# Full-height contraction for the first gain broadcast, longer tensor-engine warm-up, and a reordered vector-engine sequence in the gate/up pass for the second seven-product unit

A Trainium2 kernel in raw Bass, reviewed for correctness before it was run.

## The reference

~~~python
import math
import jax, jax.numpy as jnp
from jax import lax
import numpy as np
D_MODEL = 1024
BATCH = 1
SEQ = 512
DEPTH = 2
N_MIXERS = 2
N_RET_LAYERS = (DEPTH + 1) // 2
N_DIFF_LAYERS = DEPTH // 2
RMS_EPS = 1e-6
RET_HEADS = 4
RET_DK = D_MODEL // RET_HEADS
RET_DV = 2 * RET_DK
RET_CHUNK = 128
ROPE_BASE = 10000.0
RET_IN = 2 * RET_HEADS * RET_DK + 2 * RET_HEADS * RET_DV
DIFF_HEADS = 8
DIFF_DH = D_MODEL // (2 * DIFF_HEADS)
DIFF_DV = 2 * DIFF_DH
DIFF_IN = 4 * DIFF_HEADS * DIFF_DH + DIFF_HEADS * DIFF_DV
Q_BLOCK = 128
NEG_BIG = -1e30
REL_BUCKETS = 32
REL_MAX_EXACT = REL_BUCKETS // 2
REL_MAX_DIST = 128
D_FF = -(-8 * D_MODEL // (3 * 256)) * 256
kernel_name = "hybrid_retention_diffattn_sandwich"
def rmsnorm(x, g):
    xf = x.astype(jnp.float32)
    y = xf * lax.rsqrt(jnp.mean(xf * xf, axis=-1, keepdims=True) + RMS_EPS)
    return (y * g.astype(jnp.float32)).astype(x.dtype)
def rms_unit(xf):
    return xf * lax.rsqrt(jnp.mean(xf * xf, axis=-1, keepdims=True) + RMS_EPS)
def rotary(x, pos):
    half = x.shape[-1] // 2
    inv = ROPE_BASE ** (-jnp.arange(half, dtype=jnp.float32) / half)
    ang = pos[:, None] * inv[None, :]
    cos, sin = jnp.cos(ang), jnp.sin(ang)
    x1, x2 = x[..., :half], x[..., half:]
    return jnp.concatenate([x1 * cos - x2 * sin, x1 * sin + x2 * cos], axis=-1)
def retention_mixer(h, w_in, w_out):
    B, S, _ = h.shape
    H, C = RET_HEADS, RET_CHUNK
    n_chunks = S // C
    proj = h @ w_in
    q, k, v, gate = jnp.split(
        proj, [H * RET_DK, 2 * H * RET_DK, 2 * H * RET_DK + H * RET_DV], axis=-1)
    pos = jnp.arange(S, dtype=jnp.float32)
    q = q.astype(jnp.float32).reshape(B, S, H, RET_DK).transpose(0, 2, 1, 3)
    k = k.astype(jnp.float32).reshape(B, S, H, RET_DK).transpose(0, 2, 1, 3)
    v = v.astype(jnp.float32).reshape(B, S, H, RET_DV).transpose(0, 2, 1, 3)
    q = rotary(q, pos)
    k = rotary(k, pos) * (RET_DK ** -0.5)
    log_gamma = jnp.log1p(-(2.0 ** (-5.0 - jnp.arange(H, dtype=jnp.float32))))
    idx = jnp.arange(C, dtype=jnp.float32)
    diff = idx[:, None] - idx[None, :]
    decay_mask = jnp.where(diff[None] >= 0,
                           jnp.exp(jnp.maximum(diff, 0.0)[None] * log_gamma[:, None, None]),
                           0.0)
    q_decay = jnp.exp((idx[None, :] + 1.0) * log_gamma[:, None])[None, :, :, None]
    k_decay = jnp.exp((C - 1.0 - idx[None, :]) * log_gamma[:, None])[None, :, :, None]
    chunk_decay = jnp.exp(C * log_gamma)[None, :, None, None]
    def to_chunks(t):
        return t.reshape(B, H, n_chunks, C, t.shape[-1]).transpose(2, 0, 1, 3, 4)
    def step(state, inp):
        qc, kc, vc = inp
        inner = jnp.einsum('bhnd,bhmd->bhnm', qc, kc) * decay_mask[None]
        out = jnp.einsum('bhnm,bhme->bhne', inner, vc)
        out = out + jnp.einsum('bhnd,bhde->bhne', qc, state) * q_decay
        state = state * chunk_decay + jnp.einsum('bhmd,bhme->bhde', kc * k_decay, vc)
        return state, out
    state0 = jnp.zeros((B, H, RET_DK, RET_DV), jnp.float32)
    _, ys = lax.scan(step, state0, (to_chunks(q), to_chunks(k), to_chunks(v)))
    y = ys.transpose(1, 0, 3, 2, 4).reshape(B, S, H, RET_DV)
    y = rms_unit(y).reshape(B, S, H * RET_DV)
    y = y * jax.nn.silu(gate.astype(jnp.float32))
    return y.astype(h.dtype) @ w_out
def t5_causal_bucket(rel):
    n = jnp.maximum(rel, 0)
    nf = jnp.maximum(n, 1).astype(jnp.float32)
    large = REL_MAX_EXACT + (jnp.log(nf / REL_MAX_EXACT)
                             / math.log(REL_MAX_DIST / REL_MAX_EXACT)
                             * (REL_BUCKETS - REL_MAX_EXACT)).astype(jnp.int32)
    large = jnp.minimum(large, REL_BUCKETS - 1)
    return jnp.where(n < REL_MAX_EXACT, n, large)
def diff_attention_mixer(h, w_in, w_out, lam, subln_g, rel_table, lambda_init):
    B, S, _ = h.shape
    H, d = DIFF_HEADS, DIFF_DH
    nb = S // Q_BLOCK
    proj = h @ w_in
    q, k, v = jnp.split(proj, [2 * H * d, 4 * H * d], axis=-1)
    q = q.reshape(B, S, H, 2, d).transpose(0, 2, 3, 1, 4) * (d ** -0.5)
    k = k.reshape(B, S, H, 2, d).transpose(0, 2, 3, 1, 4)
    v = v.reshape(B, S, H, DIFF_DV).transpose(0, 2, 1, 3)
    lamf = lam.astype(jnp.float32)
    lam_full = (jnp.exp(jnp.sum(lamf[0] * lamf[1])) - jnp.exp(jnp.sum(lamf[2] * lamf[3]))
                + lambda_init)
    q_blocks = q.reshape(B, H, 2, nb, Q_BLOCK, d).transpose(3, 0, 1, 2, 4, 5)
    k_pos = jnp.arange(S, dtype=jnp.int32)
    def block(args):
        qb, bi = args
        q_pos = bi * Q_BLOCK + jnp.arange(Q_BLOCK, dtype=jnp.int32)
        rel = q_pos[:, None] - k_pos[None, :]
        bias = rel_table[t5_causal_bucket(rel)].astype(jnp.float32).transpose(2, 0, 1)
        logits = jnp.einsum('bhiqd,bhikd->bhiqk', qb, k).astype(jnp.float32)
        logits = logits + bias[None, :, None]
        logits = jnp.where(rel[None, None, None] >= 0, logits, NEG_BIG)
        p = jax.nn.softmax(logits, axis=-1)
        attn = p[:, :, 0] - lam_full * p[:, :, 1]
        return jnp.einsum('bhqk,bhkd->bhqd', attn.astype(v.dtype), v)
    o = lax.map(block, (q_blocks, jnp.arange(nb, dtype=jnp.int32)))
    o = o.transpose(1, 2, 0, 3, 4).reshape(B, H, S, DIFF_DV)
    o = rmsnorm(o, subln_g) * (1.0 - lambda_init)
    o = o.transpose(0, 2, 1, 3).reshape(B, S, H * DIFF_DV)
    return o @ w_out
def swiglu(h, w_gate, w_up, w_down):
    return (jax.nn.silu(h @ w_gate) * (h @ w_up)) @ w_down
def setup_inputs(seed: int = 0) -> dict:
    key = jax.random.key(seed)
    ks = jax.random.split(key, 12)
    f32 = jnp.float32
    nrm = jax.random.normal
    return {
        "x": nrm(ks[0], (BATCH, SEQ, D_MODEL), f32),
        "norm_gains": 1.0 + 0.05 * nrm(ks[1], (DEPTH, 4, D_MODEL), f32),
        "ret_w_in": nrm(ks[2], (N_RET_LAYERS, D_MODEL, RET_IN), f32) * D_MODEL ** -0.5,
        "ret_w_out": nrm(ks[3], (N_RET_LAYERS, RET_HEADS * RET_DV, D_MODEL), f32)
                     * (RET_HEADS * RET_DV) ** -0.5,
        "diff_w_in": nrm(ks[4], (N_DIFF_LAYERS, D_MODEL, DIFF_IN), f32) * D_MODEL ** -0.5,
        "diff_w_out": nrm(ks[5], (N_DIFF_LAYERS, DIFF_HEADS * DIFF_DV, D_MODEL), f32)
                      * (DIFF_HEADS * DIFF_DV) ** -0.5,
        "diff_lambda": 0.1 * nrm(ks[6], (N_DIFF_LAYERS, 4, DIFF_DH), f32),
        "diff_subln": 1.0 + 0.05 * nrm(ks[7], (N_DIFF_LAYERS, DIFF_DV), f32),
        "rel_bias_table": 0.5 * nrm(ks[8], (REL_BUCKETS, DIFF_HEADS), f32),
        "ffn_w_gate": nrm(ks[9], (DEPTH, D_MODEL, D_FF), f32) * D_MODEL ** -0.5,
        "ffn_w_up": nrm(ks[10], (DEPTH, D_MODEL, D_FF), f32) * D_MODEL ** -0.5,
        "ffn_w_down": nrm(ks[11], (DEPTH, D_FF, D_MODEL), f32) * D_FF ** -0.5,
    }
def reference(x, norm_gains, ret_w_in, ret_w_out, diff_w_in, diff_w_out, diff_lambda,
              diff_subln, rel_bias_table, ffn_w_gate, ffn_w_up, ffn_w_down):
    for i in range(DEPTH):
        g = norm_gains[i]
        h = rmsnorm(x, g[0])
        j = i // N_MIXERS
        if i % N_MIXERS == 0:
            m = retention_mixer(h, ret_w_in[j], ret_w_out[j])
        else:
            lambda_init = 0.8 - 0.6 * math.exp(-0.3 * i)
            m = diff_attention_mixer(h, diff_w_in[j], diff_w_out[j], diff_lambda[j],
                                     diff_subln[j], rel_bias_table, lambda_init)
        x = x + rmsnorm(m, g[1])
        h = rmsnorm(x, g[2])
        x = x + rmsnorm(swiglu(h, ffn_w_gate[i], ffn_w_up[i], ffn_w_down[i]), g[3])
    return x
_drawn_inputs = setup_inputs
def setup_inputs(seed=0):
    import zlib
    import numpy as np
    out = dict(_drawn_inputs(seed))
    spreads = {}
    factors = {}
    for name, (base, spread) in spreads.items():
        noise = np.random.default_rng([zlib.crc32(name.encode()), seed]).standard_normal(out[name].shape)
        drawn = base * np.exp(spread * noise) if base else spread * noise
        out[name] = __import__('jax').numpy.asarray(drawn.astype(out[name].dtype))
    for name, factor in factors.items():
        out[name] = (out[name] * factor).astype(out[name].dtype)
    return out
~~~

## The kernel before

This version passed the check below.

Parts that the change does not touch are left out, as marked.

~~~python
from contextlib import ExitStack
import concourse.bass as bass
import numpy as np
from concourse import mybir
F32 = mybir.dt.float32
F32R = mybir.dt.float32r
BF16 = mybir.dt.bfloat16
ACT = mybir.ActivationFunctionType
ALU = mybir.AluOpType
AX_X = mybir.AxisListType.X
P = 128
S = 512
D = 1024
ST = S // P
KT = D // P
EPS = 1e-6
BANK = 512
RET_HEADS = 4
RET_DK = D // RET_HEADS
RET_DV = 2 * RET_DK
DIFF_HEADS = 8
DIFF_DH = D // (2 * DIFF_HEADS)
DIFF_DV = 2 * DIFF_DH
GROUP = 2
GROUPS = DIFF_HEADS // GROUP
LAMBDA_INIT = 0.8 - 0.6 * float(np.exp(-0.3))
BUCKETS = 32
MASKED = 1e30
D_FF = -(-8 * D // (3 * 256)) * 256
FT = D_FF // P
UNIT = 2048
HALF = UNIT // 2
PACKED = S + 384 + P + 256
RET_OFF = {3: 0, 2: 512, 0: 896, 1: 1024}
OFF = {1: 0, 3: 256, 2: 768, 0: 1152}
KOFF = {0: 0, 1: S, 2: S + 384, 3: S + 384 + 256}
RET_UNITS = [(0, f) for f in ("B11", "B21", "Q", "K", "T1", "T2", "T3", "B22", "T4")] + [
    (h, f) for h in range(1, RET_HEADS) for f in ("Q", "K", "B11", "T1", "T2", "B21", "T3", "B22", "T4")]
RETO_U = len(RET_UNITS)
RETO_N = RET_HEADS * RET_DV // (2 * P) - 4
FFN_N = FT // 2
DOWN_N = FFN_N - 4
PLAIN = 1
GU_U = [RETO_U + RETO_N, 0]
DN_U = [GU_U[0] + 2 * PLAIN, 0]
DIFF_U = DN_U[0] + DOWN_N
DIFF_N = 4
DIFFO_U = DIFF_U + DIFF_N * GROUPS
DIFFO_N = KT // 2
GU_U[1] = DIFFO_U + DIFFO_N
DN_U[1] = GU_U[1] + 2 * PLAIN
CLOSERS = [(RETO_U, RETO_N), (DN_U[0], DOWN_N), (DIFFO_U, DIFFO_N), (DN_U[1], DOWN_N)]
CLOSER_BASE = [sum(n for _, n in CLOSERS[:c]) for c in range(4)]
PRIME = 2
# ... lines 55 to 59 left out
SEVEN = range(PLAIN, FFN_N)
BLOCKS = ("B11", "B12", "B22", "B21")
PRODUCTS = ("B11", "T2", "T1", "T3", "B21", "B22", "T4")
LEFT = {"B11": "A11", "T2": "S2", "T1": "S1", "T3": "S3", "B21": "A12", "B22": "S4", "T4": "A22"}
USED = Order((n, f) for n in SEVEN for f in PRODUCTS)
SUMS = Order([(PLAIN, f) for f in ("T1", "T2", "T3", "T4")] + [(n, f) for n in SEVEN[1:] for f in ("T1", "T2", "T4", "T3")])
HIGHS = Order([(PLAIN, f) for f in ("B11", "T2", "T1", "T3", "B21", "B22", "T4")]
              + [(n, f) for n in SEVEN[1:] for f in ("B11", "T1", "T2", "T3", "B21", "B22", "T4")])
LOWS = Order([(PLAIN, f) for f in ("B11", "T2", "T1", "T3", "B21", "B22", "T4")]
             + [(n, f) for n in SEVEN[1:] for f in ("B11", "T2", "T1", "T3", "B21", "B22", "T4")])
S_SUMS = Order((0, f) for f in ("A21", "A22", "S1", "A11", "S2", "A12", "S4", "S3"))
S_PARTS = Order((0, f) for f in ("S2", "S1", "S3", "S4"))
PIECE_LOADS = (7, 7, 8, 8, 7, 7)
DOWN = ("B11", "T1", "T2", "B21", "T3", "B22", "T4")
DOWN_USED = Order((0, f) for f in DOWN)
DOWN_SUMS = Order((0, f) for f in ("S1", "S2", "S3", "S4", "T1", "T3", "T2", "T4"))
DOWN_SPLIT = Order((0, x) for f in DOWN for x in (f, LEFT[f]))
DOWN_COPIED = Order((0, x) for x in (0, 1, 2, 3, "p1"))
DOWN_MIXED = Order((0, x) for x in ("u2", "u4", "c22", "r22", "r11", "c12", "r12", "c21", "r21"))
RET_LOADS = [(0, f) for f in ("B11", "B21", "Q", "K", "B12", "B22")] + [
    (h, f) for h in range(1, RET_HEADS) for f in ("Q", "K", "B11", "B12", "B22", "B21")]
RET_RAW = [dict(B11=0, B21=1, Q=2, K=3, B12=2, B22=3), dict(Q=0, K=2, B11=3, B12=1, B22=0, B21=2),
           dict(Q=3, K=1, B11=0, B12=2, B22=3, B21=1), dict(Q=0, K=2, B11=3, B12=1, B22=0, B21=2)]
RET_SUMS = Order([(0, f) for f in ("T1", "T3", "T2", "T4")]
                 + [(h, f) for h in range(1, RET_HEADS) for f in ("T1", "T2", "T4", "T3")])
RET_S_SUMS = Order((0, f) for f in ("S1", "S3", "S2", "S4"))
RET_S = Order((0, f) for f in ("S1", "S2", "S3", "S4"))
OUT = ("T3", "T2", "B11", "T1", "B21", "B22", "T4")
OUT_SLOT = dict(T3=0, T2=1, B11=2, T1=0, B21=1, B22=2, T4=0)
OUT_USED = Order((0, f) for f in OUT)
OUT_T_SUMS = Order((0, f) for f in ("T3", "T2", "T1", "T4"))
OUT_T_BASE = 4 * RET_HEADS
OUT_S_SUMS = Order((0, f) for f in ("S3", "S2", "S1", "S4"))
OUT_PARTS = Order((0, f) for f in ("T3", "S3", "S2", "T2", "B11", "A11", "S1", "T1", "B21", "A12", "B22", "S4", "T4", "A22"))
# ... lines 94 to 97 left out
def build(nc, A, out):
    bias_rows = nc.dram_tensor("bias_rows", (DIFF_HEADS, 640), F32, kind="Internal").ap()
    y_rows = nc.dram_tensor("y_rows", (P, RET_HEADS * RET_DV // P, S), F32, kind="Internal").ap()
    bias_tiles = nc.dram_tensor("bias_tiles", (DIFF_HEADS, P, S), F32, kind="Internal").ap()
    with ExitStack() as ctx:
        def sb(name, shape, dt=F32, within=ctx):
            return within.enter_context(nc.sbuf_tensor(name, shape, dt))
        def sem(name):
            return ctx.enter_context(nc.semaphore(name))
# ... lines 107 to 131 left out
        g_post = sb("g_post", [P, D])
        with ExitStack() as ret:
            with ExitStack() as sums:
                ret_early = sb("ret_early", [P, 4, HALF], within=sums)
            gated = sb("gated", [P, ST, RET_DV], within=ret)
            in_hi = sb("in_hi", [P, PACKED], F32R, ret)
            in_lo = sb("in_lo", [P, PACKED], F32R, ret)
            decay = sb("decay", [P, S], within=ret)
            qk_hi = sb("qk_hi", [P, 4, S], F32R, ret)
            qk_lo = sb("qk_lo", [P, 4, S], F32R, ret)
            rv_hi = sb("rv_hi", [P, ST, RET_DV], F32R, ret)
            s3_hi = sb("s3_hi", [P, HALF], F32R, ret)
            sb("under_spare_acts", [P, 2 * UNIT + 6 * HALF], within=ret)
            with ExitStack() as sums:
                rv_sum = sb("rv_sum", [P, ST, RET_DV], within=sums)
                s3_sum = sb("s3_sum", [P, HALF], within=sums)
            rv_lo = sb("rv_lo", [P, ST, RET_DV], F32R, ret)
            s3_lo = sb("s3_lo", [P, HALF], F32R, ret)
            ones = sb("ones", [1, P], F32R, ret)
            zeros = sb("zeros", [P, S], BF16, ret)
        with ExitStack() as ffn:
            hidden = sb("hidden", [P, FT, S], within=ffn)
            sil = sb("sil", [P, 2, S], within=ffn)
            spare_hi = sb("spare_hi", [P, UNIT], F32R, ffn)
            spare_lo = sb("spare_lo", [P, UNIT], F32R, ffn)
            act_hi = [sb(f"act_hi{i}", [P, 2, S], F32R, ffn) for i in range(3)]
            with ExitStack() as sums:
                act_sum = [sb(f"act_sum{i}", [P, 2, S], within=sums) for i in range(3)]
            act_lo = [sb(f"act_lo{i}", [P, 2, S], F32R, ffn) for i in range(3)]
            with ExitStack() as sums:
                down_sum = sb("down_sum", [P, 2, HALF], within=sums)
            t4_hi = sb("t4_hi", [P, HALF], F32R, ffn)
            t4_lo = sb("t4_lo", [P, HALF], F32R, ffn)
            mix = sb("mix", [P, 2, BANK], within=ffn)
        with ExitStack() as diff:
            oT = sb("oT", [P, KT, S], within=diff)
            q_hi = sb("q_hi", [P, GROUP, S], F32R, diff)
# ... lines 169 to 183 left out
        ps = ctx.enter_context(nc.psum_tensor("ps", [P, 8 * BANK], F32))
# ... lines 185 to 203 left out
        first_h_split = sem("first_h_split")
        zeros_made = sem("zeros_made")
        ones_made = sem("ones_made")
        g_spread = sem("g_spread")
        a_whole = sem("a_whole")
# ... lines 209 to 347 left out
        def two_rows(half, last=False):
            return bank(7 if last and half else v_bank[half]).rearrange("p (t j n) -> p t j n", t=2, j=GROUP)
        def first_gain(half):
            return qk_hi[0:1, half, :], qk_lo[0:1, half, :]
        def spread(src, n):
# ... lines 353 to 505 left out
        def _(sp):
# ... lines 507 to 672 left out
                load_qk(u + 2, g + 1)
                for j in range(GROUP):
                    sp.wait_ge(lg_made, 16 * g + 8 * j + 8)
                    bias_tile(2 * g + 2 + j, j)
            load_v(DIFFO_U - 2, GROUPS - 1)
            closing(2)
            gate_up(1)
            closing(3)
            for t in range(ST - 1):
                sp.wait_ge(x_added, 3 * ST + t + 1)
                sp.dma_start(out[0, t * P:(t + 1) * P, :], x[:, t, :]).then_inc(out_done, 16)
            for half in range(2):
                cols = slice(half * D // 2, (half + 1) * D // 2)
                sp.wait_ge(x_added, 4 * ST + half)
                sp.dma_start(out[0, S - P:S, cols], x[:, ST - 1, cols]).then_inc(out_done, 16)
            sp.wait_ge(out_done, 16 * (ST + 1))
        @block.gpsimd
        def _(pool):
            nc.gpsimd.memset(ones[:].bitcast(F32), 1.0).then_inc(ones_made, 1)
            nc.gpsimd.memset(expo[:], -0.5).then_inc(set_up, 1)
            nc.gpsimd.memset(eps[:], EPS).then_inc(set_up, 1)
            pool.wait_ge(set_up, 3)
            def rsqrt(mean_sq, ms_sem, ms_n, out_ap, done, cols):
                nc.gpsimd.tensor_tensor(out_ap, mean_sq, eps[:, 0:cols], ALU.add).then_inc(ms_sem, 1)
                pool.wait_ge(ms_sem, ms_n)
                nc.gpsimd.tensor_tensor(out_ap, out_ap, expo[:, 0:cols], ALU.pow).then_inc(done, 1)
            def pre(c, t):
                pool.wait_ge(pre_ssq, ST * c + t + 1)
                rsqrt(ssq[:, 4 + t:5 + t], pre_ms, ST * c + t + 1, rstd[:, 4 + t:5 + t], pre_rstd, 1)
            def post(c, t):
                pool.wait_ge(post_ssq, ST * c + t + 1)
                rsqrt(ssq[:, t:t + 1], post_ms, ST * c + t + 1, rstd[:, t:t + 1], post_rstd, 1)
            def boundary(c):
                post(c, 0)
                post(c, 1)
                if c == 3:
                    post(c, 2)
                    last = rstd[:, ST - 1:ST]
                    pool.wait_ge(post_ssq, 4 * ST)
                    nc.gpsimd.tensor_tensor(last, ssq[:, 12:13], eps[:, 0:1], ALU.add).then_inc(post_ms, 1)
                    pool.wait_ge(post_ssq, 4 * ST + 1)
                    pool.wait_ge(post_ms, 4 * ST)
                    nc.gpsimd.tensor_tensor(last, last, ssq[:, 3:4], ALU.add).then_inc(post_ms, 1)
                    pool.wait_ge(post_ms, 4 * ST + 1)
                    nc.gpsimd.tensor_tensor(last, last, expo[:, 0:1], ALU.pow).then_inc(post_rstd, 1)
                    return
                pre(c + 1, 0)
# ... lines 720 to 726 left out
            for h in range(RET_HEADS):
                pool.wait_ge(ret_ssq, ST * h + ST)
                rsqrt(ssq[:, 8:12], ret_ms, h + 1, rstd[:, 8:12], ret_rstd, ST)
            boundary(0)
            boundary(1)
            def scale_second(head, j):
                pool.wait_ge(lam_scaled, head + 1)
                for t in range(ST):
                    e1 = lg[j][:, 1, OFF[t]:OFF[t] + (t + 1) * P]
                    nc.gpsimd.tensor_tensor(e1, e1, stat[j][:, 20 + t:21 + t].to_broadcast([P, (t + 1) * P]),
                                            ALU.mult).then_inc(e1_scaled, 1)
            with pool.Fori(0, GROUPS - 1) as g:
                for j in range(GROUP):
                    scale_second(2 * g + j, j)
            scale_second(DIFF_HEADS - 2, 0)
            u = DIFFO_U + 1
            high, rest = weight_parts(u % 2)
            pool.wait_ge(w_hi_made, u + 1)
            pool.wait_ge(lg_made, 8 * (DIFF_HEADS - 1) + 2)
            nc.gpsimd.tensor_tensor(rest[:, HALF:UNIT], raw[u % 2][:, HALF:UNIT], high[:, HALF:UNIT].bitcast(F32),
                                    ALU.subtract).then_inc(pool_split, 1)
            scale_second(DIFF_HEADS - 1, 1)
# ... lines 749 to 751 left out
        def _(act):
# ... lines 753 to 757 left out
            nc.scalar.activation(lam[:, 6:7], expo[:, 0:1], ACT.Square).then_inc(warm, 1)
            def prep(u, slot, high=None, used=None, size=UNIT):
                act.wait_ge(w_used, (u - 1 if used is None else used) + PRIME)
                act.wait_ge(raw_in[slot], 8 * (u - RETO_U - slot) + 16)
                high = w_hi[slot][:] if high is None else high
                nc.scalar.activation(high, raw[slot][:, 0:size], ACT.Copy).then_inc(w_hi_made, 1)
            def mean_square(src, col, done, before):
                for s, count in before:
# ... lines 766 to 828 left out
            def down_high(l, f):
# ... lines 830 to 832 left out
                elif j < 3:
                    act.wait_ge(w_used, DN_U[l] + j + 2 + PRIME)
                else:
                    act.wait_ge(dn_used, DOWN_USED.at(l, 0, DOWN[j - 3]))
# ... lines 837 to 847 left out
            def keep_rows(l):
                for t in range(ST):
                    if t < ST - 1:
                        act.wait_ge(dn_row, (ST - 1) * l + t + 1)
                    else:
                        act.wait_ge(w_used, DN_U[l] + 4 + PRIME)
                    nc.scalar.activation(kept_row(t), bank(2 * t, 2), ACT.Copy).then_inc(dn_copied, 1)
            def down_by_seven(c):
# ... lines 856 to 984 left out
            def gate_up(l):
# ... lines 986 to 994 left out
                for n in SEVEN:
                    more = n < FFN_N - 1
                    if n > PLAIN:
                        second_silu(l, n - 1)
                    copy_p1(l, n)
                    if n == PLAIN:
                        form_high(l, n, "B21")
                        left_high(l, "S4")
                        form_high(l, n, "B22")
                        form_high(l, n, "T4")
                    if more:
                        form_high(l, n + 1, "B11")
                    if n > PLAIN:
                        form_high(l, n, "T4")
                    if more:
                        form_high(l, n + 1, "T1")
                        form_high(l, n + 1, "T2")
                    else:
                        act.wait_ge(form_used, USED.at(l, n, "T1"))
                        prep(DN_U[l], first)
                        a_high(2 * l + 1, 0, first)
                    first_silu(l, n)
                    if more:
                        for f in ("T3", "B21", "B22"):
                            form_high(l, n + 1, f)
            act.wait_ge(gpre_in, 16)
            for half in range(2):
                nc.scalar.activation(first_gain(half)[0], g_pre[0:1, half * BANK:(half + 1) * BANK], ACT.Copy).then_inc(first_hi_made, 1)
            pre_square(0, 0)
            def first_w_high(k, done):
                cols = slice(k * BANK, (k + 1) * BANK)
                nc.scalar.activation(w_hi[0][:, cols], ret_raw(0, "B11")[:, cols], ACT.Copy).then_inc(done, 1)
            def first_h_high(half, turned, done):
                act.wait_ge(turned, 1)
                nc.scalar.activation(h_hi[:, 4 * half:4 * half + 4, 0:P], turned_rows(0, 0)[:, 4 * half:4 * half + 4, :],
                                     ACT.Copy).then_inc(done, 1)
            act.wait_ge(first_in, 16)
            first_w_high(0, first_hi_made)
            first_h_high(0, first_turned, first_h_hi)
            first_w_high(1, first_hi_made)
            pre_square(0, 1)
            act.wait_ge(ret_in[0], 16)
            first_w_high(2, first_hi_made)
            first_w_high(3, w_hi_made)
            first_h_high(1, pre_turned, h_hi_made)
# ... lines 1040 to 1063 left out
            def qk_high(h, j):
                act.wait_ge(rot_made, 2 * h + 1 + j)
                if h:
                    act.wait_ge(inner_mm[1], h)
                nc.scalar.activation(qk_hi[:, 2 * j:2 * j + 2, :], tmp[:, 0, :].rearrange("p (a s) -> p a s", a=2),
                                     ACT.Copy).then_inc(qk_hi_made, 1)
            def copy_first(h, t):
# ... lines 1071 to 1149 left out
            act.wait_ge(bias_stored, 16)
            diagonals = bass.AP(tensor=bias_rows.tensor, offset=bias_rows.offset + P - 1, ap=[[640, DIFF_HEADS], [-1, P], [1, S]])
            act.dma_start(bias_tiles, diagonals).then_inc(bias_spread, 16)
            for h in range(RET_HEADS):
# ... lines 1154 to 1275 left out
            act.wait_ge(w_used, u + 2 + PRIME)
            v_high(1, last=True)
            aT_high(head)
            prep(DIFFO_U + 2, s0, spare_hi[:], used=DIFFO_U)
            o_square(head, 0)
            aT_high(head + 1)
            factor(head, 0)
            o_square(head + 1, 1)
            a_high(2, 2, 2)
            factor(head + 1, 1)
            prep(DIFFO_U + 3, s1, w_hi[s0][:], used=DIFFO_U + 1)
            a_high(2, 3, 0)
            boundary(2)
            gate_up(1)
            closing(3)
        @block.vector
        def _(dve):
            nc.vector.memset(zeros[:], 0.0).then_inc(zeros_made, 1)
            nc.vector.memset(rel[BUCKETS:BUCKETS + 1, :], MASKED).then_inc(set_up, 1)
            dve.sem_inc(w_split, PRIME)
            dve.sem_inc(w_used, PRIME)
            dve.sem_inc(hid_made, 1)
            dve.sem_inc(oT_made, 2)
            def low(out_ap, whole, high, done):
                nc.vector.tensor_tensor(out_ap, whole, high.bitcast(F32), ALU.subtract).then_inc(done, 1)
            def prep(u, slot, place=None):
                high, rest = weight_parts(slot if place is None else place)
                dve.wait_ge(w_hi_made, u + 1)
                low(rest, raw[slot][:], high, w_split)
            def pre_scale(c, t):
                dve.wait_ge(pre_rstd, ST * c + t + 1)
                if t == 0 and c:
                    dve.wait_ge(gpre_in, 16 * (c + 1))
                if c == 0 and t >= 2:
                    dve.wait_ge(pre_turned, t - 1)
                if c == 1 and t == 0:
                    dve.wait_ge(y_stored, 64 * RET_HEADS)
# ... lines 1313 to 1361 left out
            def boundary(c):
# ... lines 1363 to 1385 left out
                if c % 2 == 0:
                    weight_sum(c // 2, PLAIN, "T1")
                    weight_sum(c // 2, PLAIN, "T2")
                pre_low(c + 1, 2)
                pre_low(c + 1, 3)
            def a_low(c, i, slot):
                dve.wait_ge(a_hi_made, CLOSER_BASE[c] + i + 1)
                high, rest = act_parts[slot]
                low(rest[:], close_in(c, i), high[:], a_split)
            def down_left_sum(l, f, a, b, op):
                for x in (a, b):
# ... lines 1397 to 1420 left out
            def down_low(l, f):
                dve.wait_ge(dn_hi, DOWN_SPLIT.at(l, 0, f))
                high, rest = weight_parts(down_slot(l, f))
                low(rest, down_whole(f), high, dn_split)
                dve.wait_ge(dn_hi, DOWN_SPLIT.at(l, 0, LEFT[f]))
                high, rest = down_act(l, f)
                low(rest, down_left(LEFT[f]), high, dn_split)
            def down_add(outs, a, b):
                for out_ap, x, y in zip(outs, a, b):
# ... lines 1430 to 1511 left out
            def out_low(f):
                dve.wait_ge(out_hi_made, OUT_PARTS.at(0, 0, f))
                high, rest = weight_parts(OUT_SLOT[f])
                low(rest, out_whole(f), high, out_split)
            def out_left_low(f):
                dve.wait_ge(out_hi_made, OUT_PARTS.at(0, 0, LEFT[f]))
                high, rest = out_act(f)
                low(rest, out_left(LEFT[f]), high, out_split)
            def out_by_seven():
                def used(f):
# ... lines 1522 to 1594 left out
            def left_low(l, f):
                dve.wait_ge(s_hi_made, S_PARTS.at(l + 1, 0, f))
                hi, lo = left(f)
                low(lo, left_sum(f), hi, s_split)
            def weight_sum(l, n, f):
                a, b = {"T1": ("B12", "B11"), "T2": ("B22", "T1"), "T4": ("B21", "T2"), "T3": ("B22", "B12")}[f]
                for x in (a, b):
# ... lines 1602 to 1608 left out
                nc.vector.tensor_tensor(form_sum(l, n, f), whole_a, whole_b, ALU.subtract).then_inc(t_made, 1)
            def form_low(l, n, f):
                dve.wait_ge(form_hi_made, HIGHS.at(l, n, f))
                hi, lo = form(l, f)
                low(lo, piece(l, n, f) if f[0] == "B" else form_sum(l, n, f), hi, form_split)
            def make_u2(l, n):
                dve.wait_ge(p1_copied, seventh(l, n))
                if seventh(l, n) > 1:
                    dve.wait_ge(hid2_made, seventh(l, n) - 1)
                dve.wait_ge(form_used, USED.at(l, n, "T2"))
                nc.vector.tensor_tensor(u2, bank(quarter_bank(n, "b")), p1, ALU.add).then_inc(u2_made, 1)
            def make_u4(l, n):
                dve.wait_ge(u2_made, seventh(l, n))
                dve.wait_ge(form_used, USED.at(l, n, "T1"))
                nc.vector.tensor_tensor(u4, bank(quarter_bank(n, "c")), u2, ALU.add).then_inc(u4_made, 1)
            def make_c22(l, n):
                dve.wait_ge(u4_made, seventh(l, n))
                dve.wait_ge(form_used, USED.at(l, n, "T3"))
# ... lines 1627 to 1645 left out
            def gate_up(l):
# ... lines 1647 to 1655 left out
                left_add(l, "S4", "A12", "S2", ALU.subtract)
                form_low(l, PLAIN, "B11")
                left_low(l, "S2")
                form_low(l, PLAIN, "T2")
                left_low(l, "S1")
                form_low(l, PLAIN, "T1")
                left_add(l, "S3", "A11", "A21", ALU.subtract)
                weight_sum(l, PLAIN, "T3")
                left_low(l, "S3")
                form_low(l, PLAIN, "T3")
                plain_hidden(l, 0)
                for n in SEVEN:
                    more = n < FFN_N - 1
                    if n == PLAIN:
                        make_u2(l, n)
                        form_low(l, n, "B21")
                        left_low(l, "S4")
                        make_u4(l, n)
                        form_low(l, n, "B22")
                        weight_sum(l, n, "T4")
                        form_low(l, n, "T4")
                        make_c22(l, n)
                        form_low(l, n + 1, "B11")
                        for f in ("T1", "T2", "T4"):
                            weight_sum(l, n + 1, f)
                        form_low(l, n + 1, "T2")
                        form_low(l, n + 1, "T1")
                        weight_sum(l, n + 1, "T3")
                        make_c12(l, n)
                        form_low(l, n + 1, "T3")
                        first_hidden(l, n)
                        continue
                    make_c21(l, n - 1)
                    form_low(l, n, "B21")
                    second_hidden(l, n - 1)
                    form_low(l, n, "B22")
                    if more:
                        form_low(l, n + 1, "B11")
                    make_u2(l, n)
                    form_low(l, n, "T4")
                    if more:
                        weight_sum(l, n + 1, "T1")
                    make_u4(l, n)
                    if more:
                        weight_sum(l, n + 1, "T2")
                        weight_sum(l, n + 1, "T4")
                    else:
                        prep(DN_U[l], u % 2)
                    make_c22(l, n)
                    if more:
                        form_low(l, n + 1, "T2")
                        form_low(l, n + 1, "T1")
                        weight_sum(l, n + 1, "T3")
                    else:
                        a_low(2 * l + 1, 0, u % 2)
                    make_c12(l, n)
                    if more:
                        form_low(l, n + 1, "T3")
                    first_hidden(l, n)
            dve.wait_ge(gpre_in, 16)
            for half in range(2):
                dve.wait_ge(first_hi_made, half + 1)
                high, rest = first_gain(half)
                low(rest, g_pre[0:1, half * BANK:(half + 1) * BANK], high, first_split)
            pre_scale(0, 0)
            first = ret_raw(0, "B11")
            def first_w_low(k, made, count, done):
                dve.wait_ge(made, count)
                cols = slice(k * BANK, (k + 1) * BANK)
                low(w_lo[0][:, cols], first[:, cols], w_hi[0][:, cols], done)
            def first_h_low(half, made, done):
                dve.wait_ge(made, 1)
                ks = slice(4 * half, 4 * half + 4)
                low(h_lo[:, ks, 0:P], turned_rows(0, 0)[:, ks, :], h_hi[:, ks, 0:P], done)
            def second_scale(half, done):
                cols = slice(half * BANK, (half + 1) * BANK)
                nc.vector.scalar_tensor_tensor(out=scaled_row(0, 1)[:, cols], in0=x[:, 1, cols], scalar=rstd[:, 5:6],
                                               in1=bank(6 + half), op0=ALU.mult, op1=ALU.mult).then_inc(done, 1)
            def second_low(half, made, done):
# ... lines 1735 to 1808 left out
            def qk_low(h, j):
                dve.wait_ge(qk_hi_made, 2 * h + 1 + j)
                low(qk_lo[:, 2 * j:2 * j + 2, :], ac, qk_hi[:, 2 * j:2 * j + 2, :], qk_split)
            def inner_decay(h, part):
                dve.wait_ge(inner_mm[part], h + 1)
                b = ret_banks(h, "inner")
                if part:
                    nc.vector.tensor_tensor(flat_tmp[:, 1024:1280], bank(b)[:, 0:256], decay[:, 0:256],
                                            ALU.mult).then_inc(inner_rest, 1)
# ... lines 1818 to 1862 left out
            def b21_low(at, made, count, done):
                dve.wait_ge(made, count)
                high, rest = ret_parts(0, "B21")
                low(rest[:, at], ret_raw(0, "B21")[:, at], high[:, at], done)
            pre_scale(0, 2)
            b21_low(slice(0, HALF), first_hi_made, 6, first_split)
# ... lines 1869 to 2088 left out
        def _(pe):
            def three(out_ap, a_hi, a_lo, b_hi, b_lo, start, stop, shared=False):
                nc.tensor.matmul(out_ap, a_hi, b_hi, start=start, stop=False, skip_group_check=shared)
                nc.tensor.matmul(out_ap, a_hi, b_lo, start=False, stop=False, skip_group_check=shared)
                return nc.tensor.matmul(out_ap, a_lo, b_hi, start=False, stop=stop, skip_group_check=shared)
            def column_tile(w, m, out_bank, cols=slice(0, S), between=None):
                wh, wl = (x.rearrange("p (k n) -> p k n", k=KT)[:, :, m * P:(m + 1) * P] for x in w)
# ... lines 2096 to 2124 left out
            def turn_rows(c, t):
# ... lines 2126 to 2130 left out
                for k in range(KT):
                    mm = nc.tensor.transpose(rows[:, k, :], scaled_row(c, t)[:, k * P:(k + 1) * P], ident[:])
                mm.then_inc(pre_turned, 1)
            def turn_second(half, scaled, count, turned):
                pe.wait_ge(scaled, count)
                for k in range(4 * half, 4 * half + 4):
                    mm = nc.tensor.transpose(turned_rows(0, 1)[:, k, :], scaled_row(0, 1)[:, k * P:(k + 1) * P], ident[:])
                mm.then_inc(turned, 1)
            def bank_part(weights, acts, b, k, start, stop, shared=False):
# ... lines 2140 to 2252 left out
            def gate_up(l):
                after_closing(2 * l)
                for n in SEVEN:
# ... lines 2256 to 2262 left out
                        pe.wait_ge(u2_made, before)
                    product(l, n, "T2", "b", True, True)
                    if n >= PLAIN + 2:
                        pe.wait_ge(c12_made, before)
                    product(l, n, "T1", "c", True, True)
                    if n >= PLAIN + 2:
                        pe.wait_ge(c21_made, before)
                    product(l, n, "T3", "d", True, True)
                    pe.wait_ge(p1_copied, seventh(l, n))
                    product(l, n, "B21", "a", False, True)
                    pe.wait_ge(u4_made, seventh(l, n))
                    product(l, n, "B22", "c", False, True)
                    pe.wait_ge(c22_made, seventh(l, n))
                    product(l, n, "T4", "d", False, True)
            def warm_up(n):
                for _ in range(n):
                    nc.tensor.matmul(bank(3), zeros[:, 0:P], zeros[:], start=True, stop=True)
            pe.wait_ge(zeros_made, 1)
            warm_up(9)
            pe.wait_ge(ones_made, 1)
            for half in range(2):
                high, rest = first_gain(half)
                pe.wait_ge(first_split, half + 1)
                nc.tensor.matmul(bank(6 + half), ones[:], high, start=True, stop=False)
                mm = nc.tensor.matmul(bank(6 + half), ones[:], rest, start=False, stop=True)
            mm.then_inc(g_spread, 1)
            warm_up(4)
            pe.wait_ge(const_in, 16)
            rows = turned_rows(0, 0)
            for half, (scaled, turned) in enumerate(((first_scaled, first_turned), (pre_scaled, pre_turned))):
                pe.wait_ge(scaled, 1)
                for k in range(4 * half, 4 * half + 4):
                    mm = nc.tensor.transpose(rows[:, k, :], tmp[:, 2, k * P:(k + 1) * P], ident[:])
                mm.then_inc(turned, 1)
            warm_up(2)
            def product_rows(h, f, name, t, start, before=None):
                wh, wl = (quarter(w) for w in ret_parts(h, f))
                a_hi, a_lo = ret_left(LEFT[f])
                at = slice(t * P, (t + 1) * P)
                for k in range(4):
                    if before:
                        before(k)
                    mm = three(bank(ret_banks(h, name) + t), a_hi[:, k, at], a_lo[:, k, at], wh[:, k, :], wl[:, k, :],
                               start and k == 0, k == 3, shared=True)
                return mm
            def left_product(h, f, name, start):
                pe.wait_ge(w_split, unit(h, f) + 1 + PRIME)
                if h == 0 and LEFT[f][0] == "S":
                    pe.wait_ge(s_split, RET_S.at(0, 0, LEFT[f]))
                product_rows(h, f, name, 0, start)
                product_rows(h, f, name, 1, start).then_inc(w_used, 1)
            def scores_in(h, first):
                b = ret_banks(h, "inner")
                for m in ((0, 1, 3) if first else (2,)):
                    n = (ST - m) * P
                    at = {0: 0, 1: 512, 3: 896, 2: 0}[m]
                    for d in range(2):
                        ks = slice(m * P, (m + 1) * P)
                        mm = three(bank(b, 2)[:, at:at + n], qk_hi[:, 2 + d, ks], qk_lo[:, 2 + d, ks],
                                   qk_hi[:, d, m * P:S], qk_lo[:, d, m * P:S], d == 0, d == 1)
                mm.then_inc(inner_mm[0 if first else 1], 1)
            def ret_out(h):
# ... lines 2325 to 2332 left out
            def turn_y(h):
                for t in range(ST):
                    pe.wait_ge(y_made, ST * h + t + 1)
                    b = turned_y(h, t)
                    for a in range(4):
                        mm = nc.tensor.transpose(bank(b)[:, a * P:(a + 1) * P], gated[:, t, a * P:(a + 1) * P], ident[:])
                    mm.then_inc(y_turned, 1)
            def first_rows(k):
                if k == 0:
                    pe.wait_ge(first_h_split, 1)
                if k < 3:
                    if k == 2:
                        warm_up(2)
                    pe.wait_ge(first_split, k + 3)
                else:
# ... lines 2348 to 2368 left out
            for at, n in ((0, BANK), (BANK, 640 - BANK)):
                mm = nc.tensor.matmul(ps[0:DIFF_HEADS, 6 * BANK + at:6 * BANK + at + n], rel[:],
                                      tmp[0:BUCKETS + 1, 0, at:at + n], start=True, stop=True)
            mm.then_inc(bias_mm, 1)
# ... lines 2373 to 2467 left out
            def attention_scores(head, j):
                pe.wait_ge(q_split, head + 1)
                pe.wait_ge(k_split, head + 1)
                for n, pair in enumerate(PAIRS):
                    if n == 2:
                        pe.wait_ge(k_split, GROUP)
                    if n == len(PAIRS) - 1:
                        pe.wait_ge(shared_bank, head + 1)
                    for part in range(3):
                        for t, i in pair:
                            d = slice(DIFF_DH * i, DIFF_DH * (i + 1))
                            q = (q_hi, q_hi, q_lo)[part][d, j, t * P:(t + 1) * P]
                            k = (k_hi, k_lo, k_hi)[part][d, j, 0:(t + 1) * P]
                            mm = nc.tensor.matmul(scores(t, i), q, k, start=part == 0, stop=part == 2)
                            if n == 1 and part == 2 and t == 1:
                                mm.then_inc(shared_bank, 1)
                mm.then_inc(qk_mm, 1)
# ... lines 2485 to 2499 left out
            def mean_squares(head, j):
                pe.wait_ge(o_sq_split, head + 1)
                nc.tensor.matmul(bank(square_bank[j]), ones_sq[:], sq_hi[j][:], start=True, stop=False)
                nc.tensor.matmul(bank(square_bank[j]), ones_sq[:], sq_lo[j][:], start=False, stop=True).then_inc(o_mean_mm, 1)
            def v_tiles(half, last=False):
                for t in (2 * half, 2 * half + 1):
# ... lines 2506 to 2578 left out
LAST_ROWS = [(0, 0), (0, 1), (1, 0), (1, 1), (2, 0), (2, 1), (0, 2), (1, 2), (0, 3), (2, 2), (1, 3), (2, 3)]
POST_PLACE = (0, 1, 1, 0)
def pre_place(c, t):
    return 2 if c == 0 else (2, 0, 2, 1)[t]
PAIRS = [[(3, 0), (3, 1)], [(1, 0), (0, 1)], [(2, 0), (2, 1)], [(0, 0), (1, 1)]]
ORDER = sum(PAIRS, [])
# ... lines 2585 to 2604 left out
NAMES = ["x", "norm_gains", "ret_w_in", "ret_w_out", "diff_w_in", "diff_w_out", "diff_lambda", "diff_subln",
         "rel_bias_table", "ffn_w_gate", "ffn_w_up", "ffn_w_down"]
def kernel(**inputs):
# ... lines 2608 to 2611 left out
    for name, a in [*((n, inputs[n]) for n in NAMES), *constants().items()]:
        a = np.ascontiguousarray(a)
        arrays[f"in_{name}"] = a
        args[name] = nc.dram_tensor(f"in_{name}", a.shape, mybir.dt.from_np(a.dtype), kind="ExternalInput").ap()
    out = nc.dram_tensor("out", (1, S, D), F32, kind="ExternalOutput").ap()
# ... lines 2617 to 2620 left out
~~~

## The change

The first gain broadcast becomes a matmul over all 128 partitions: `ones` grows to a matrix whose row 0 is one and whose other rows are zero, and the gain's high and low parts sit in row 0 of zero-filled `qk_hi` and `qk_lo`. With a few extra warm-up matmuls, this is meant to keep the tensor engine busy enough at the start. In `gate_up`, the vector engine handles unit `PLAIN + 1` much as it handles unit `PLAIN`. It makes `u2`, `u4`, the `T4` remainder and `c22` before it prepares the next unit's pieces, so that the tensor engine gets its last products sooner.

~~~diff
--- before.py
+++ after.py
@@ -146,9 +146,9 @@
                 rv_sum = sb("rv_sum", [P, ST, RET_DV], within=sums)
                 s3_sum = sb("s3_sum", [P, HALF], within=sums)
             rv_lo = sb("rv_lo", [P, ST, RET_DV], F32R, ret)
             s3_lo = sb("s3_lo", [P, HALF], F32R, ret)
-            ones = sb("ones", [1, P], F32R, ret)
+            ones = sb("ones", [P, P], F32R, ret)
             zeros = sb("zeros", [P, S], BF16, ret)
         with ExitStack() as ffn:
             hidden = sb("hidden", [P, FT, S], within=ffn)
             sil = sb("sil", [P, 2, S], within=ffn)
@@ -687,9 +687,11 @@
                 sp.dma_start(out[0, S - P:S, cols], x[:, ST - 1, cols]).then_inc(out_done, 16)
             sp.wait_ge(out_done, 16 * (ST + 1))
         @block.gpsimd
         def _(pool):
-            nc.gpsimd.memset(ones[:].bitcast(F32), 1.0).then_inc(ones_made, 1)
+            nc.gpsimd.memset(ones[:].bitcast(F32), 0.0).then_inc(ones_made, 1)
+            pool.wait_ge(ones_made, 1)
+            nc.gpsimd.memset(ones[0:1, :].bitcast(F32), 1.0).then_inc(ones_made, 1)
             nc.gpsimd.memset(expo[:], -0.5).then_inc(set_up, 1)
             nc.gpsimd.memset(eps[:], EPS).then_inc(set_up, 1)
             pool.wait_ge(set_up, 3)
             def rsqrt(mean_sq, ms_sem, ms_n, out_ap, done, cols):
@@ -1017,8 +1019,9 @@
                     if more:
                         for f in ("T3", "B21", "B22"):
                             form_high(l, n + 1, f)
             act.wait_ge(gpre_in, 16)
+            act.wait_ge(zeros_made, 3)
             for half in range(2):
                 nc.scalar.activation(first_gain(half)[0], g_pre[0:1, half * BANK:(half + 1) * BANK], ACT.Copy).then_inc(first_hi_made, 1)
             pre_square(0, 0)
             def first_w_high(k, done):
@@ -1290,8 +1293,10 @@
             closing(3)
         @block.vector
         def _(dve):
             nc.vector.memset(zeros[:], 0.0).then_inc(zeros_made, 1)
+            for part in (qk_hi, qk_lo):
+                nc.vector.memset(part[:, 0:2, :].bitcast(F32), 0.0).then_inc(zeros_made, 1)
             nc.vector.memset(rel[BUCKETS:BUCKETS + 1, :], MASKED).then_inc(set_up, 1)
             dve.sem_inc(w_split, PRIME)
             dve.sem_inc(w_used, PRIME)
             dve.sem_inc(hid_made, 1)
@@ -1688,21 +1693,30 @@
                     make_c21(l, n - 1)
                     form_low(l, n, "B21")
                     second_hidden(l, n - 1)
                     form_low(l, n, "B22")
-                    if more:
+                    if n == PLAIN + 1:
+                        make_u2(l, n)
+                        make_u4(l, n)
+                        form_low(l, n, "T4")
+                        make_c22(l, n)
                         form_low(l, n + 1, "B11")
-                    make_u2(l, n)
-                    form_low(l, n, "T4")
-                    if more:
-                        weight_sum(l, n + 1, "T1")
-                    make_u4(l, n)
-                    if more:
-                        weight_sum(l, n + 1, "T2")
-                        weight_sum(l, n + 1, "T4")
+                        for f in ("T1", "T2", "T4"):
+                            weight_sum(l, n + 1, f)
                     else:
-                        prep(DN_U[l], u % 2)
-                    make_c22(l, n)
+                        if more:
+                            form_low(l, n + 1, "B11")
+                        make_u2(l, n)
+                        form_low(l, n, "T4")
+                        if more:
+                            weight_sum(l, n + 1, "T1")
+                        make_u4(l, n)
+                        if more:
+                            weight_sum(l, n + 1, "T2")
+                            weight_sum(l, n + 1, "T4")
+                        else:
+                            prep(DN_U[l], u % 2)
+                        make_c22(l, n)
                     if more:
                         form_low(l, n + 1, "T2")
                         form_low(l, n + 1, "T1")
                         weight_sum(l, n + 1, "T3")
@@ -1712,8 +1726,9 @@
                     if more:
                         form_low(l, n + 1, "T3")
                     first_hidden(l, n)
             dve.wait_ge(gpre_in, 16)
+            dve.wait_ge(zeros_made, 3)
             for half in range(2):
                 dve.wait_ge(first_hi_made, half + 1)
                 high, rest = first_gain(half)
                 low(rest, g_pre[0:1, half * BANK:(half + 1) * BANK], high, first_split)
@@ -2277,25 +2292,24 @@
             def warm_up(n):
                 for _ in range(n):
                     nc.tensor.matmul(bank(3), zeros[:, 0:P], zeros[:], start=True, stop=True)
             pe.wait_ge(zeros_made, 1)
-            warm_up(9)
-            pe.wait_ge(ones_made, 1)
+            warm_up(10)
+            pe.wait_ge(ones_made, 2)
             for half in range(2):
-                high, rest = first_gain(half)
                 pe.wait_ge(first_split, half + 1)
-                nc.tensor.matmul(bank(6 + half), ones[:], high, start=True, stop=False)
-                mm = nc.tensor.matmul(bank(6 + half), ones[:], rest, start=False, stop=True)
+                nc.tensor.matmul(bank(6 + half), ones[:], qk_hi[:, half, :], start=True, stop=False)
+                mm = nc.tensor.matmul(bank(6 + half), ones[:], qk_lo[:, half, :], start=False, stop=True)
             mm.then_inc(g_spread, 1)
-            warm_up(4)
+            warm_up(5)
             pe.wait_ge(const_in, 16)
             rows = turned_rows(0, 0)
             for half, (scaled, turned) in enumerate(((first_scaled, first_turned), (pre_scaled, pre_turned))):
                 pe.wait_ge(scaled, 1)
                 for k in range(4 * half, 4 * half + 4):
                     mm = nc.tensor.transpose(rows[:, k, :], tmp[:, 2, k * P:(k + 1) * P], ident[:])
                 mm.then_inc(turned, 1)
-            warm_up(2)
+            warm_up(4)
             def product_rows(h, f, name, t, start, before=None):
                 wh, wl = (quarter(w) for w in ret_parts(h, f))
                 a_hi, a_lo = ret_left(LEFT[f])
                 at = slice(t * P, (t + 1) * P)
~~~

## The check

The check is the build for the chip, then a run in the instruction-level simulator with its race detector on. The run must end, and the outputs must be finite and agree with the reference within bounds. The ways it can end:

A. it passes
B. a data race: two accesses to the same memory (SBUF, PSUM or DRAM) that nothing orders, a PSUM bank conflict among them
C. a semaphore race: a wait that different increments can meet, or an increment or clear that is not ordered with a wait and can change what the wait sees
D. deadlock or hang: instructions wait on each other for ever, whether the build finds the cycle, the simulator stops, or the run times out
E. NaN or inf turns up in an output or on the way
F. wrong values: finite, but they differ from the reference by more than the check allows
G. a read of memory that was never written or still holds another tile's data, or an access out of bounds
H. the build refuses the kernel: no space, an operand or instruction that the hardware rules do not allow, or a check of the builder such as low-precision accumulation
I. the chip stops the program with an error

## The review, before the run

**Gain broadcast.** `ones` keeps its 512 bytes per partition, so no later address moves. Pool clears it (`ones_made` 1), waits for 1, sets row 0 (`ones_made` 2), and PE waits for 2. Safe.

`zeros_made` is incremented three times, all by DVE in order: `zeros`, `qk_hi`, `qk_lo`. PE's wait for 1 still means `zeros`. ACT waits for 3 before writing row 0 of `qk_hi`. DVE waits for 3 before `low` writes row 0 of `qk_lo`. PE waits `first_split`, whose DVE increments follow both the memsets and `first_hi_made`. The product is `1 * gain` plus 127 terms `0 * 0`, so there is no NaN and no wrong value.

Later writers of `qk_hi[:, 0:2]` and `qk_lo[:, 0:2]` already had to follow the row 0 read by the same PE instructions. The memset through `.bitcast(F32)` has a precedent in `ones`. `ret_early` spans 16 KiB over `gated`, `in_hi` and part of `in_lo`, and does not reach `qk_hi`.

**Warm-up.** Only the number of in-order writes to bank 3 changes. No semaphore is involved.

**Gate/up, progress.** `FFN_N` is 11, so units 1 to 10 run and the new branch is n = 2 with `more` true. `make_u2`, `make_u4` and `make_c22` wait on PE products T2, T1 and T3 of unit 2, none of which needs unit 3. ACT's T1 and T2 of unit 3 wait for sums that DVE still makes. The sum order T1, T2, T4, T3 matches `SUMS`. No cycle.

**Gate/up, remainders as PE sees them.** The new DVE order for unit 2 is B21, B22, T4, then B11 of unit 3, which agrees with `LOWS`. PE's T4 also waits `c22_made`. Safe.

**Gate/up, high parts as DVE sees them.** This deserves the least trust. `form_low` waits `dve.wait_ge(form_hi_made, HIGHS.at(l, n, f))`. `HIGHS` lists seven entries per unit ending in T4, so T4 of unit 2 is number 14 and B11 of unit 3 is number 15 (taking `at` as the usual per-layer index plus one).

ACT's actual sequence is:
- Unit 1 gives numbers 1 to 7.
- B11, T1, T2, T3, B21, B22 of unit 2 give 8 to 13.
- In trip n = 2, ACT runs `form_high(l, n + 1, "B11")` first (number 14), then `form_high(l, n, "T4")` (number 15).

The table and the program are therefore swapped at this pair. The old DVE order hid this. `form_low(l, 3, "B11")` came first and waited for 15, which covers T4 of unit 2, so the later wait for 14 did not matter.

The new branch calls `form_low(l, n, "T4")` before `form_low(l, n + 1, "B11")`. Its wait for 14 is met by the B11 copy. DVE then reads T4's high part while ACT's copy into it, increment 15, is unordered.

Other edges do not close this. `make_u2` waits `p1_copied`, which ACT raises before both copies. `u2_made`, `hid2_made` and the `form_used` waits for T2 and T1 do not depend on ACT's T4 copy. `second_hidden(l, 1)` depends on `second_silu(l, 1)`, which is earlier still.

If the read did come early, the high part would still be unit 1's T4, giving a finite but wrong remainder. It is initialised memory, so there is no unwritten read. All increments come from ACT in order, so it is a data race and not a semaphore race. Units 3 and up keep the old order, and unit 1's ACT order agrees with the table.

The remaining doubt is the unseen body of `form_high`, and whether the detector credits only the increment the wait demands.

Chances: A 14%, B 77%, C 2%, D 2%, E 0.5%, F 3%, G 0.5%, H 1%, I 0%.

Forecast: B

## The result

The version failed with a data race.

~~~text
RaceCondition: Single-core race (core 0)
READ(t4_hi) without proper synchronization with prior op WRITE(t4_hi) which is Activation instruction #226, but this READ is only synchronized with Activation instructions through #225.
Prior Instruction I-1291 : ACT Activation wait:S[t_made]>=7 out=[dt.float32r@t4_hi_set:[[1024, 128], [1, 1024]]] in=[dt.float32@g_pre_set:[[1024, 128], [1, 1024]], 0, 1, 0] func=ActivationFunctionType.Copy  update:S[form_hi_made]++1
Current Instruction I-3061 : DVE TensorTensor wait:S[form_hi_made]>=14 out=[dt.float32r@t4_lo_set:[[1024, 128], [1, 1024]]] in=[dt.float32@g_pre_set:[[1024, 128], [1, 1024]], dt.float32@t4_hi_set:[[1024, 128], [1, 1024]]] op=AluOpType.subtract  update:S[form_split]++1
~~~

## The repair

A later version passed the same check. Against the failing version:

~~~diff
--- before.py
+++ after.py
@@ -998,21 +998,24 @@
                     more = n < FFN_N - 1
                     if n > PLAIN:
                         second_silu(l, n - 1)
                     copy_p1(l, n)
                     if n == PLAIN:
                         form_high(l, n, "B21")
                         left_high(l, "S4")
                         form_high(l, n, "B22")
                         form_high(l, n, "T4")
+                    t4_first = n == PLAIN + 1
+                    if t4_first:
+                        form_high(l, n, "T4")
                     if more:
                         form_high(l, n + 1, "B11")
-                    if n > PLAIN:
+                    if n > PLAIN and not t4_first:
                         form_high(l, n, "T4")
                     if more:
                         form_high(l, n + 1, "T1")
                         form_high(l, n + 1, "T2")
                     else:
                         act.wait_ge(form_used, USED.at(l, n, "T1"))
                         prep(DN_U[l], first)
                         a_high(2 * l + 1, 0, first)
                     first_silu(l, n)
~~~

## Why

The fault is a semaphore count that names the wrong copy, with no earlier wait left to cover the right one. `form_low` waits with `dve.wait_ge(form_hi_made, HIGHS.at(l, n, f))`. Each such wait names its own copy only if `HIGHS` lists the high copies in the order in which ACT issues them.

For each unit after `PLAIN` the table reads `("B11", "T1", "T2", "T3", "B21", "B22", "T4")`. With seven entries for unit 1, layer 0, the T4 of unit 2 has place 14 and the B11 of unit 3 has place 15.

ACT issues something else. In trip n = 2 (`PLAIN + 1`) it runs `form_high(l, n + 1, "B11")` under `if more:`, and only then `form_high(l, n, "T4")` under `if n > PLAIN:`. Unit 1 gives increments 1 to 7. The six earlier copies of unit 2 give 8 to 13. So B11 of unit 3 raises `form_hi_made` to 14, and T4 of unit 2 raises it to 15.

The version before the change had the same mismatch and passed. There, DVE ran `form_low(l, n + 1, "B11")` before `form_low(l, n, "T4")`. The first waits for 15, which covers the T4 copy too, so the later wait for 14 demanded nothing new.

The change adds, under `if n == PLAIN + 1:`, a sequence in which `form_low(l, n, "T4")` comes before `form_low(l, n + 1, "B11")`. The wait for 14 now stands alone and is met by the B11 copy.

The message agrees number by number. The DVE instruction waits `S[form_hi_made]>=14` and reads `t4_hi_set`. The ACT write waits `S[t_made]>=7`. In `SUMS`, unit 1 has four entries and unit 2 begins T1, T2, T4, so 7 is the T4 sum of unit 2 in layer 0. DVE is synchronised "through #225" while the write is #226, one ACT instruction short. By the printed order, the instruction just before the T4 copy is the B11 copy.

The repair adds `t4_first = n == PLAIN + 1`, runs `form_high(l, n, "T4")` before `form_high(l, n + 1, "B11")` in that trip, and skips the later T4 copy with `if n > PLAIN and not t4_first:`. The T4 copy then raises the count to 14 and the B11 copy to 15, as `HIGHS` says. The wait for 14 is met by the write it is meant to cover, so this is a cure and not a silencing. The move leaves ACT able to proceed on `t_made`: the T4 sum of unit 2 is made by DVE in the `n == PLAIN` trip.

Every line of the repair serves this. The zero-filled gain rows, the enlarged `ones`, the `zeros_made` waits and the warm-up counts do not appear in it, and the repaired version passed with them as they were.

Trips n = 3 and later keep the swapped pair in ACT and table. They also keep the DVE order that waits for the higher number first, so the mismatch stays harmless there. The last unit has no next B11, and its T4 really is its seventh copy.

The run stopped at layer 0. The printed code repeats the pattern in layer 1, but that layer of the failing version was not run to a verdict. The evidence also does not show how far apart the copy and the read were in time, or whether wrong bytes were read.

## On a chip

It could do harm: the Trainium skill's architecture overview says engines run in parallel and are ordered only by semaphores, so DVE could subtract the previous unit's `t4_hi` or a half-written one, giving a finite but wrong `t4_lo`. Whether the actual timing lets DVE arrive that early is not shown; in the code the `u2` and `u4` additions stand before the read and may delay it past the copy.

## The review in hindsight

The review named the cause and the letter. The deciding step was to number ACT's copies in program order and set them beside `HIGHS`: "The table and the program are therefore swapped at this pair." It then explained why the earlier version passed: "The old DVE order hid this", because the wait for 15 came first.

It also looked for another edge that might close the gap, through `p1_copied`, `u2_made`, `hid2_made` and `form_used`, and found none. The tool message confirms that none exists. The condition it stated, that `at` is the index plus one, is borne out by the printed wait of 14. Its separation of a data race from a semaphore race also held, since one engine makes the increments in order. There is no real flaw in the argument that led to the forecast.

## What to carry to other kernels

When a wait's value comes from a table of expected order, number the producer's increments in its own program order and compare them with the table, entry by entry. A swapped pair can pass unnoticed while the consumer first waits for the higher number, so a change that only reorders the consumer can expose it. After such a reorder, check for every moved wait that the increment reaching its value belongs to the data then read, and repair by making the producer order and the table agree.
